# A change to a kernel

A Trainium2 kernel in Tile. Each change is traced through the code before it is run; then its result is given, and at the end why.

## The inputs

From the reference program:

~~~python
D_MODEL = 1024
BATCH = 1
SEQ = 512
DEPTH = 2
N_MIXERS = 4
EPS = 1e-6
Q_BLOCK = 128
D_FF = 4 * D_MODEL
DSA_HEADS = 8
DSA_HEAD_DIM = D_MODEL // DSA_HEADS
IDX_HEADS = 8
IDX_DIM = 64
TOPK_MAX = 256
DSA_IN = 3 * D_MODEL + IDX_HEADS * IDX_DIM + IDX_DIM + IDX_HEADS
CONV_WIDTH = 31
MLA_HEADS = 16
MLA_Q_LORA = 384
MLA_KV_LORA = 256
MLA_NOPE = 64
MLA_ROPE = 32
MLA_V = 64
ROPE_THETA = 10000.0
MLA_IN = MLA_Q_LORA + MLA_KV_LORA + MLA_ROPE
GDN_HEADS = 8
GDN_DK = 128
GDN_DV = 128
GDN_CONV = 4
GDN_CHUNK = 64
GDN_HK = GDN_HEADS * GDN_DK
GDN_HV = GDN_HEADS * GDN_DV
GDN_IN = 2 * GDN_HK + 2 * GDN_HV + 2 * GDN_HEADS
_first_inputs = first_inputs
_narrow_inputs = first_inputs
N_EVEN = (DEPTH + 1) // 2
N_ODD = DEPTH // 2
NORM_EPS = 1e-6
RG_WIDTH = D_MODEL
RG_HEADS = 8
RG_HEAD_DIM = RG_WIDTH // RG_HEADS
RG_CONV = 4
RG_C = 8.0
RG_CONV_LEFT = 2
SC_WIDTH = D_MODEL
SC_CONV = 3
SC_CONV_LEFT = 1
EVEN_IN = 2 * RG_WIDTH + 4 * SC_WIDTH
EVEN_MIX = RG_WIDTH + SC_WIDTH
def setup_inputs(seed=0):
    out = dict(first_inputs(seed))
    for name, value in second_inputs(seed + 1).items():
        if name != "x":
            out[name + "_2"] = value
    return out
def setup_inputs(seed=0):
    import zlib
    import numpy as np
    out = dict(_drawn_inputs(seed))
    spreads = {}
    factors = {'even_norm_post_2': 2.693,
     'rg_conv_b_2': 8.0,
     'rg_gate_b_2': 8.0,
     'odd_norm_post_2': 3.616,
     'gla_norm_g_2': 3.165}
    for name, (base, spread) in spreads.items():
        noise = np.random.default_rng([zlib.crc32(name.encode()), seed]).standard_normal(out[name].shape)
        drawn = base * np.exp(spread * noise) if base else spread * noise
        out[name] = __import__('jax').numpy.asarray(drawn.astype(out[name].dtype))
    for name, factor in factors.items():
        out[name] = (out[name] * factor).astype(out[name].dtype)
    return out
~~~

## The kernel

This version passes the check below. Parts that the changes do not touch are left out, as marked.

~~~python
from contextlib import ExitStack
import concourse.bass as bass
import concourse.tile as tile
from concourse import mybir
from concourse._compat import with_exitstack
F32 = mybir.dt.float32
F32R = mybir.dt.float32r
U32 = mybir.dt.uint32
AF = mybir.ActivationFunctionType
ALU = mybir.AluOpType
PSUM = bass.MemoryType.PSUM
P = 128
NT = 512
# ... lines 14 to 18 left out
TAPS = 31
# ... lines 20 to 24 left out
for _m in range(8):
    XZ.append(("z", _m))
    if _m < 5:
        XZ.append(("x", _m + 3))
VEC = {}
_n = 0
for _name, _w in (
    ("gmix", 16), ("gmlp", 16), ("gfin", 8), ("bpw1", 16), ("bdw", 8),
    ("lng", 8), ("lnb", 8), ("bpw2", 8), ("epre", 8), ("epost", 8), ("rcw", 32), ("rcb", 8),
    ("rgb", 32), ("rlam", 16), ("scw", 24), ("opre", 8), ("opost", 8), ("bgl", 8), ("glg", 2),
    ("ikg", 1), ("ikb", 1), ("wtap", 8 * TAPS),
):
    VEC[_name] = _n
    _n += _w
# ... lines 39 to 45 stand in the diff
    ctx.enter_context(tc.manual_schedule())
    const = ctx.enter_context(tc.tile_pool(name="const", bufs=1))
    stage = ctx.enter_context(tc.tile_pool(name="stage", bufs=1))
    ring = ctx.enter_context(tc.tile_pool(name="ring", bufs=1))
    big = ctx.enter_context(tc.tile_pool(name="big", bufs=1))
    ps = ctx.enter_context(tc.tile_pool(name="ps", bufs=1, space=PSUM))
    R = 3
    AHEAD = 4
    RGH, XAB, DCH, HDH, TKH, FIN = 0.7, 6, 2, 1.3, 1.5, 0.8
    PQ = 2
    XCUTS, WCUTS = [(0, 1), (1, 2), (2, 4), (4, 6), (6, 8)], {1: 256, 2: 512, 4: 768, 6: 1024}
    HEAT, NHEAT = 128, 10
# ... lines 58 to 63 left out
    def psum(tag, name):
        n = {"mm": 3, "a": 2, "b": 2, "c": 1}[tag]
        return ps.tile([P, NT], F32, tag=tag, name=name, bufs=n)
    st = {"split": 0, "dma": 0, "lo": [dve], "own": None, "credit": 0.0, "rot": 0}
    staged, ready = {}, {}
    def dma_to(p):
        while st["dma"] <= min(p, NCH - 1):
            j = st["dma"]
            t = stage.tile([P, 1024], F32, tag="stg", name="stg", bufs=AHEAD)
            nc.sync.dma_start(t, wall[j])
            staged[j] = t
            st["dma"] += 1
    def slot(pool_, n):
        return [pool_.tile([P, 1024], F32R, tag=t, name=t, bufs=n) for t in ("whi", "wlo")]
    def split_to(i):
        while st["split"] <= min(i, NCH - 1):
            c = st["split"]
            dma_to(c + AHEAD - 1)
            src = staged.pop(c)
            own = st["own"](c) if st["own"] else None
            hi, lo = own or slot(ring, R)
            eng = st["lo"][c % len(st["lo"])]
            act.activation(hi, src, AF.Copy)
            eng.tensor_tensor(out=lo, in0=src, in1=hi, op=ALU.subtract)
            ready[c] = (hi, lo)
            st["split"] += 1
# ... lines 90 to 95 left out
    bg = []
    WAIT = 1
    def step(n=1.0):
        if n == "all":
            for g in list(bg):
                try:
                    next(g)
                except StopIteration:
                    bg.remove(g)
            return
        st["credit"] += n
        while st["credit"] >= 1.0 and bg:
            for g in list(bg):
                try:
                    if next(g) == WAIT:
                        continue
                    st["credit"] -= 1.0
                    bg.remove(g)
                    bg.insert(st["rot"], g)
                except StopIteration:
                    bg.remove(g)
# ... lines 117 to 119 left out
        if not bg:
            st["credit"] = 0.0
    def drain():
        while bg:
            step()
    def mac(o, hi, lo, k, w, xh, xl, first, last, ns=slice(0, NT)):
        pe.matmul(o, lhsT=hi[:, w], rhs=xh[:, k, ns], start=first, stop=False)
        pe.matmul(o, lhsT=hi[:, w], rhs=xl[:, k, ns], start=False, stop=False)
        pe.matmul(o, lhsT=lo[:, w], rhs=xh[:, k, ns], start=False, stop=last)
    def chunk(o, xh, xl, hook=0, wt=None, ks=range(KD), ns=slice(0, NT)):
        hi, lo = wt or weights()
        for k in ks:
            mac(o, hi, lo, k, slice(k * P, (k + 1) * P), xh, xl, k == 0, k == KD - 1, ns)
            if k % 2 and hook:
                step(hook)
    HALVES = [slice(0, 64), slice(64, P)]
    HT = [slice(0, NT // 2), slice(NT // 2, NT)]
    def kouter2(xh, xl, lag, feed, after, tick=lambda: None, finish=None):
# ... lines 138 to 140 left out
        def part(half, k, n):
            hi, lo = wp[k]
            w = slice((n % 2) * 256, (n % 2) * 256 + 256)
            mac(outs[half][n // 2][:, w], hi, lo, k, slice(n * P, (n + 1) * P), xh, xl, k == 0 and n % 2 == 0, k == KD - 1 and n % 2 == 1, HT[half])
# ... lines 145 to 166 left out
    nc.sync.dma_start(vec[:, :NEED], vecs[:, :NEED])
    def V(name, i=0, n=1):
        o = VEC[name] + i
        return vec[:, o:o + n]
    warm = const.tile([P, 1], F32, name="warm")
    dve.memset(warm, 0.0)
    act.activation(warm, warm, AF.Copy)
# ... lines 174 to 176 left out
    w01 = [stage.tile([P, 1024], F32, tag="stg", name="stg", bufs=AHEAD) for c in range(2)]
    at = 0
    for k0, k1 in XCUTS:
        nc.sync.dma_start(h[:, k0:k1, :], xT[:, k0:k1, :])
        if k1 in WCUTS:
            for c in range(2):
                nc.sync.dma_start(w01[c][:, at:WCUTS[k1]], wall[c][:, at:WCUTS[k1]])
            at = WCUTS[k1]
    st["dma"] = 2
# ... lines 186 to 194 left out
    onesc = const.tile([P, 1], F32, name="onesc")
    dve.memset(onesc, 1.0 / 1024)
    eps = const.tile([P, 1], F32, name="eps")
    dve.memset(eps, EPS)
    nc.sync.dma_start(vec[:, NEED:], vecs[:, NEED:])
    dma_to(AHEAD - 1)
    rs2 = const.tile([P, NT], F32, name="rs2")
# ... lines 202 to 206 left out
    def operand(k, g, ts=slice(0, NT), eng=dve):
        act.activation(XH[:, k, ts], h[:, k, ts], AF.Copy, scale=g)
        if eng is pool:
            t = tmp("hg")
            pool.tensor_scalar(t[:, ts], h[:, k, ts], g, None, op0=ALU.mult)
            pool.tensor_tensor(out=XL[:, k, ts], in0=t[:, ts], in1=XH[:, k, ts], op=ALU.subtract)
        else:
            dve.scalar_tensor_tensor(XL[:, k, ts], h[:, k, ts], g, XH[:, k, ts].bitcast(F32), op0=ALU.mult, op1=ALU.subtract)
    def add_sq(k, src, acc, scale=1.0, eng=pool):
        if k == 0:
            act.activation(acc, src, AF.Square, scale=scale)
        else:
            t = tmp("sq")[:, :src.shape[-1]]
            act.activation(t, src, AF.Square, scale=scale)
            eng.tensor_tensor(out=acc, in0=acc, in1=t, op=ALU.add)
# ... lines 222 to 226 left out
    def spread(dst, cols, js=range(4), tag="c"):
        b = psum(tag, "spread")
        for j in js:
            pe.transpose(b[:, j * P:(j + 1) * P], cols[:, j:j + 1].to_broadcast([P, P]), ident)
        s = slice(js[0] * P, (js[-1] + 1) * P)
        act.activation(dst[:, s], b[:, s], AF.Copy)
    def small(name):
        return const.tile([P, 4], F32, tag="small", name=name, bufs=6)
    def rsqrt_cols(dst, src):
        s = small("sd")
        n = src.shape[-1]
        act.activation(s[:, :n], src, AF.Sqrt, bias=eps)
        dve.reciprocal(dst, s[:, :n])
    rc = const.tile([P, 4], F32, name="rc")
    def stats(acc):
        m = psum("c", "mean")
        means(m, acc, 0, onesc)
# ... lines 244 to 247 left out
    def split(dh, dl, src):
        act.activation(dh, src, AF.Copy)
        dve.tensor_tensor(out=dl, in0=src, in1=dh, op=ALU.subtract)
    with ExitStack() as d1:
# ... lines 252 to 263 left out
        at = 0
        for k in range(KD):
            operand(k, V("gmix", k))
            if k + 1 in WCUTS:
                ws = slice(at, WCUTS[k + 1])
                for c in range(2):
                    act.activation(w2[c][0][:, ws], w01[c][:, ws], AF.Copy)
                    dve.tensor_tensor(out=w2[c][1][:, ws], in0=w01[c][:, ws], in1=w2[c][0][:, ws], op=ALU.subtract)
                at = WCUTS[k + 1]
        cur[0] = st["split"] = 2
# ... lines 274 to 290 left out
        for m in range(1, 4):
            first.append(psum("mm" if m < 2 else "a", "qi"))
            chunk(first[-1], XH, XL)
            if m == 1:
                st["lo"] = [pool]
# ... lines 296 to 301 left out
        def qsplit(m):
            for i, (a, b) in enumerate((HALVES, HALVES[::-1])):
                act.activation(qi[a, 2 * m + i, :], qf[a, m, :], AF.Copy)
                dve.tensor_tensor(out=qi[b, 2 * m + i, :], in0=qf[a, m, :], in1=qi[a, 2 * m + i, :].bitcast(F32), op=ALU.subtract)
        def prep():
            yield
            act.activation(rT, rc, AF.Copy)
# ... lines 309 to 311 left out
            act.activation(wiT, pt.rearrange("p (j c) -> p j c", j=4)[:, :, 64:72], AF.Copy, scale=8 ** -0.5 * 64 ** -0.5)
# ... lines 313 to 318 left out
            dve.tensor_tensor(out=d[0:64], in0=kw[0:64], in1=mu[0:64], op=ALU.subtract)
# ... lines 320 to 330 left out
            for j in range(4):
                pe.transpose(rb[0:64, j * P:(j + 1) * P], ri[:, j:j + 1].to_broadcast([P, 64]), ident)
            dve.tensor_tensor(out=d[0:64], in0=d[0:64], in1=rb[0:64], op=ALU.mult)
            dve.tensor_scalar(d[0:64], d[0:64], V("ikg")[0:64], V("ikb")[0:64], op0=ALU.mult, op1=ALU.add)
            for a in HALVES:
                act.activation(kiH[a], d[0:64], AF.Copy)
            for a in HALVES:
                dve.tensor_tensor(out=kiL[a], in0=d[0:64], in1=kiH[0:64].bitcast(F32), op=ALU.subtract)
# ... lines 339 to 343 left out
        def index(j):
            w = (j + 1) * P
            for hh in range(8):
                a = HALVES[hh % 2]
# ... lines 348 to 368 left out
        bg.extend(index(j) for j in range(1, 4))
# ... lines 370 to 373 left out
        for g in range(2):
            acc = [psum("mm", "v0"), psum("mm", "v1"), psum("a", "v2"), psum("a", "v3")]
            for c in range(4):
                hi, lo = weights()
# ... lines 378 to 489 left out
    def mlp(after, halves=False):
# ... lines 491 to 545 left out
    with ExitStack() as e:
        cp = e.enter_context(tc.tile_pool(name="conv", bufs=1))
# ... lines 548 to 666 left out
        def lin_half(m, o, ts=slice(0, NT), half=None):
# ... lines 668 to 670 left out
            if not half and m >= DIRECT:
                ud.append(cp.tile([P, TAPS - 1 + NT], F32, tag="u", name="u", bufs=4))
# ... lines 673 to 741 left out
        for c in range(10):
# ... lines 743 to 750 left out
            wait.append((lin_half if c % 2 else gate_half, m, o))
            if c >= 2:
                while wait:
# ... lines 754 to 802 left out
    with ExitStack() as e:
# ... lines 804 to 811 left out
        gp = e2.enter_context(tc.tile_pool(name="rg", bufs=1))
        def softplus_neg():
            lam = V("rlam", 0, 16)
            al = gp.tile([P, 16], F32, name="al")
            act.activation(al, lam, AF.Abs)
            ex = gp.tile([P, 16], F32, name="ex")
            act.activation(ex, al, AF.Exp, scale=-1.0)
            de = gp.tile([P, 16], F32, name="de")
            dve.tensor_scalar(de, ex, 2.0, None, op0=ALU.add)
            dve.reciprocal(de, de)
            s = gp.tile([P, 16], F32, name="s1")
            dve.tensor_tensor(out=s, in0=ex, in1=de, op=ALU.mult)
            s2 = gp.tile([P, 16], F32, name="s2")
            dve.tensor_tensor(out=s2, in0=s, in1=s, op=ALU.mult)
            pl = gp.tile([P, 16], F32, name="pl")
            dve.memset(pl, 1.0 / 19)
            for n in (17, 15, 13, 11, 9, 7, 5, 3, 1):
                dve.tensor_tensor(out=pl, in0=pl, in1=s2, op=ALU.mult)
                dve.tensor_scalar(pl, pl, 1.0 / n, None, op0=ALU.add)
            dve.tensor_tensor(out=pl, in0=pl, in1=s, op=ALU.mult)
            mn = gp.tile([P, 16], F32, name="mn")
            dve.tensor_scalar(mn, lam, -1.0, 0.0, op0=ALU.mult, op1=ALU.max)
            dve.scalar_tensor_tensor(cx, pl, 2.0, mn, op0=ALU.mult, op1=ALU.add)
            dve.tensor_scalar(cx, cx, 8.0, None, op0=ALU.mult)
            dve.tensor_scalar(ncx, cx, -1.0, None, op0=ALU.mult)
        def comb_a():
            m = psum("c", "mean")
            means(m, sacc, 0, onesc)
            means(m, sacc2, 4, onesc)
# ... lines 841 to 848 left out
        def comb_b():
            spread(rs2, comb["r2"])
            spread(rs, rc, tag="b")
            pool.tensor_tensor(out=rq, in0=rs2, in1=rs2, op=ALU.mult)
        xas, zas, gw = {}, set(), {}
        def gate_split():
            t = gw.pop("st")
            wh = gp.tile([P, 1024], F32R, tag="gwh", name="gwh", bufs=1)
            wl = gp.tile([P, 1024], F32R, tag="gwl", name="gwl", bufs=1)
            act.activation(wh, t, AF.Copy)
            pool.tensor_tensor(out=wl, in0=t, in1=wh, op=ALU.subtract)
            gw["w"] = (wh, wl)
        def gate_load(g):
            t = gp.tile([P, 1024], F32, tag="gst", name="gst", bufs=1)
            nc.sync.dma_start(t, gwall[g])
            gw["st"] = t
        def rg(m):
            while m not in xas:
                yield
            xa = xas.pop(m)
            u = gp.tile([P, NT], F32, tag="ua", name="ua", bufs=2)
            w0 = VEC["rcw"] + m * 4
            dve.tensor_scalar(u, xa[:, 0:NT], vec[:, w0:w0 + 1], V("rcb", m), op0=ALU.mult, op1=ALU.add)
            for k in range(1, 4):
                dve.scalar_tensor_tensor(u, xa[:, k:k + NT], vec[:, w0 + k:w0 + k + 1], u, op0=ALU.mult, op1=ALU.add)
            yield
            uh = gp.tile([P, NT], F32R, tag="uah", name="uah", bufs=2)
            ul = gp.tile([P, NT], F32R, tag="ual", name="ual", bufs=2)
# ... lines 877 to 881 left out
            for d in range(2):
                for g in range(2):
                    q = (m % 2) * 4 + d * 2 + g
                    w = slice(q * P, (q + 1) * P)
# ... lines 886 to 889 left out
                    s = gp.tile([P, NT], F32, tag="ri", name="ri", bufs=5)
                    act.activation(s, o, AF.Sigmoid, bias=V("rgb", m * 4 + d * 2 + g))
# ... lines 892 to 897 left out
            while m not in zas:
# ... lines 899 to 903 left out
            for d in range(2):
                t = gp.tile([P, NT], F32, tag="th", name="th", bufs=2)
                act.activation(t, si[d, 0], AF.Tanh, scale=cx[:, 2 * m + d:2 * m + d + 1])
                th.append(t)
                pool.tensor_tensor(out=si[d, 1], in0=si[d, 1], in1=u, op=ALU.mult)
            yield
            for d in range(2):
                a = gp.tile([P, NT], F32, tag="aa", name="aa", bufs=2)
                act.activation(a, si[d, 0], AF.Exp, scale=ncx[:, 2 * m + d:2 * m + d + 1])
                act.activation(si[d, 0], a, AF.Square)
                dve.scalar_tensor_tensor(th[d], si[d, 0], 1.0, th[d], op0=ALU.add, op1=ALU.mult)
                aa.append(a)
            yield
            for d in range(2):
                act.activation(th[d], th[d], AF.Sqrt)
                dve.tensor_tensor(out=th[d], in0=si[d, 1], in1=th[d], op=ALU.mult)
                hh = gp.tile([P, NT], F32, tag="hh", name="hh", bufs=2)
                if d == 0:
                    dve.tensor_tensor_scan(hh, aa[d], th[d], 0.0, op0=ALU.mult, op1=ALU.add)
                else:
                    dve.tensor_tensor_scan(hh[:, ::-1], aa[d][:, ::-1], th[d][:, ::-1], 0.0, op0=ALU.mult, op1=ALU.add)
                hs.append(hh)
                yield
            pool.tensor_tensor(out=hs[0], in0=hs[0], in1=hs[1], op=ALU.add)
# ... lines 928 to 930 left out
        def do_xa(m):
            o = psum("mm", "xa")
            chunk(o, XH, XL, hook=RGH)
            xaw.append((m, o))
# ... lines 935 to 940 left out
            if m >= 2:
                if m == 2:
                    comb_b()
                while xaw:
                    put_xa(*xaw.pop(0))
        xaw = []
        def put_xa(m, o):
            xa = gp.tile([P, NT + 3], F32, tag="xa", name="xa", bufs=XAB)
            pool.memset(xa[:, 0:2], 0.0)
            pool.memset(xa[:, NT + 2:], 0.0)
            dve.tensor_tensor(out=xa[:, 2:NT + 2], in0=o, in1=rs2, op=ALU.mult)
            xas[m] = xa
            bg.append(rg(m))
        def do_za(m):
            o = psum("mm" if m else "a", "za")
            chunk(o, XH, XL, hook=RGH)
            dve.tensor_tensor(out=sz[:, m, :], in0=o, in1=rs2, op=ALU.mult)
            zas.add(m)
        for kind, m in XZ:
            (do_xa if kind == "x" else do_za)(m)
        for m in range(8):
# ... lines 962 to 964 left out
            act.activation(gcs, o, AF.Copy)
# ... lines 966 to 976 left out
            for k in (1, 2):
                dve.scalar_tensor_tensor(cv, cpad[:, k:k + NT], vec[:, w0 + k:w0 + k + 1], cv, op0=ALU.mult, op1=ALU.add)
            pool.tensor_tensor(out=cv, in0=cv, in1=rs2, op=ALU.mult)
# ... lines 980 to 990 left out
            dve.tensor_tensor(out=z, in0=o, in1=rs2, op=ALU.mult)
# ... lines 992 to 1000 left out
            dve.scalar_tensor_tensor(h[:, m, :], h[:, m, :], V("gfin", m), rs, op0=ALU.mult, op1=ALU.mult)
        acc = yb
        for m in range(8):
            o = psum("mm", "wob")
            chunk(o, XH, XL, hook=2 if m < 2 else 0)
            act.activation(acc[:, m, :], o, AF.Copy)
# ... lines 1007 to 1016 left out
        def add_a(m, o, ts):
            a = acc[:, m, ts]
            dve.tensor_tensor(out=a, in0=o, in1=a, op=ALU.add)
            add_sq(m, a, sacc[:, ts], eng=dve if m == 7 else pool)
        wts = {}
        for m in range(5):
            if m == 3:
                c0 = cur[0] - 3
                b0 = st["split"]
                st["own"] = lambda c: slot(wp2, 2) if (c - b0) % 5 < 2 and c < c0 + 16 else None
                st["lo"] = [pool]
# ... lines 1028 to 1030 left out
            add_a(m, o, slice(0, NT))
        def norm_a(half):
            js = range(2 * half, 2 * half + 2)
            mt = psum("b", "mean")
            means(mt, sacc, 0, onesc, js)
# ... lines 1036 to 1038 left out
        def next_x(m, ts):
            t = tmp("yn")
            dve.scalar_tensor_tensor(t[:, ts], acc[:, m, ts], V("epost", m), rs[:, ts], op0=ALU.mult, op1=ALU.mult)
            dve.tensor_tensor(out=h[:, m, ts], in0=h[:, m, ts], in1=t[:, ts], op=ALU.add)
        def next_op(m, ts):
            operand(m, V("opre", m), ts)
            add_sq(m, h[:, m, ts], sacc[:, ts])
        fed = [0, 0]
        def feed(half, k):
            while fed[half] <= min(k + 1, KD - 1):
# ... lines 1049 to 1055 left out
        for half in range(2):
            for m in range(5, 8):
# ... lines 1058 to 1060 left out
                hi, lo = wts[m]
                for k in range(KD):
                    mac(o[:, :NT // 2], hi, lo, k, slice(k * P, (k + 1) * P), BH, BL, k == 0, k == KD - 1, HT[half])
# ... lines 1064 to 1071 left out
        eo = ctx.enter_context(ExitStack())
        odd = {}
        def after(half, k, outs):
# ... lines 1075 to 1082 left out
            if half and k == 5:
                act.activation(*(w.rearrange("p (k c) -> p k c", k=KD)[:, :, 96:] for w in ready[c0 + 8 + 8]), AF.Copy)
            if half and k == KD - 2:
                st["own"] = None
                st["lo"] = [dve]
                e.close()
                odd["op"] = eo.enter_context(tc.tile_pool(name="odd", bufs=1))
                odd["e2"] = ExitStack()
                odd["gp"] = odd["e2"].enter_context(tc.tile_pool(name="gla", bufs=1))
                odd["qs"] = [ExitStack(), ExitStack()]
                for i in (1, 0):
                    qp = odd["qs"][i].enter_context(tc.tile_pool(name=f"qk{i}", bufs=1, side="right"))
# ... lines 1095 to 1097 left out
        def tick():
            tk.append(1)
# ... lines 1100 to 1104 left out
        def raw(half, outs):
            for q in range(4):
                dst = odd[q % 2][0][:, 2 * (q // 2):2 * (q // 2) + 2, HT[half]]
                src = outs[half][q].rearrange("p (a b) -> p a b", a=2)
                if q % 2:
                    dve.tensor_copy(dst, src)
                else:
                    act.activation(dst, src, AF.Copy)
        raw(1, kouter2(XH, XL, 3, feed, after, tick))
    with eo as e:
        op, e2, gp = odd["op"], odd["e2"], odd["gp"]
        tmp_pool[:] = [op, 6]
        vS = gp.tile([P, 4, 1024], F32, name="vS2")
        def qkt(hd, back, key):
            return odd[hd // 2][back][:, 2 * key + hd % 2, :]
        lrT = sacc2
# ... lines 1121 to 1132 stand in the diff
            pool.memset(mf, 1.0)
# ... lines 1134 to 1139 stand in the diff
        ones256 = gp.tile([P, 1], F32, name="ones256")
        pool.memset(ones256, 1.0 / 256)
        lro = psum("mm", "lr")
        hi, lo = weights()
        for k in range(KD):
            ks = slice(k * P, (k + 1) * P)
            if k:
                pe.matmul(lro[0:96], lhsT=hi[:, k * P:k * P + 96], rhs=XL[:, k, :], start=False, stop=False)
            pe.matmul(lro, lhsT=hi[:, ks], rhs=XH[:, k, :], start=k == 0, stop=k == KD - 1)
# ... lines 1149 to 1156 stand in the diff
        E = {}
# ... lines 1158 to 1165 stand in the diff
            dve.tensor_tensor(out=lrT, in0=lro, in1=rs, op=ALU.mult)
            act.activation(lrs, lrT, AF.Copy)
            dve.tensor_tensor(out=lrs[32:64], in0=lrT[32:64], in1=lrs[32:64].bitcast(F32), op=ALU.subtract)
            for hd in range(4):
                for key in range(2):
                    t = qkt(hd, 0, key)
# ... lines 1172 to 1219 stand in the diff
            live.append(hd)
            U = {}
            for d in range(2):
                qt, kt = E[hd, d]
                s = psum("b", "gsc")
                for p in range(4):
                    pp = slice(p * P, (p + 1) * P)
                    pe.matmul(s[:, pp], lhsT=kt[:, pp], rhs=qt[:, pp], start=True, stop=True)
                dve.copy_predicated(Sm[d], mk[d], s.rearrange("p (a b) -> p a b", a=4))
            Sc = hp.tile([P, 4, P], F32, tag="Sc", name="Sc", bufs=2)
            pool.tensor_tensor(out=Sc, in0=Sm[0], in1=Sm[1], op=ALU.add)
            yield
            while kb:
                yield WAIT
            kb.append(hd)
            order = [list(range(3)), list(range(3, 0, -1))]
            kts = []
            for d in range(2):
                kt = E[hd, d][1]
                t = psum("b", "ktT")
                for p in order[d]:
                    pp = slice(p * P, (p + 1) * P)
                    pe.transpose(t[:, pp], kt[:, pp], ident)
                k_ = hp.tile([P, NT], F32, tag="kTs", name="kTs", bufs=3)
                sl = slice(0, 3 * P) if d == 0 else slice(P, 4 * P)
                act.activation(k_[:, sl], t[:, sl], AF.Copy)
                kts.append(k_)
# ... lines 1247 to 1249 left out
            for i in range(3):
# ... lines 1251 to 1254 left out
                for d in range(2):
                    p = order[d][i]
                    gm = gam[hd, d]
# ... lines 1258 to 1261 left out
                    else:
                        q = order[d][i - 1]
                        dve.scalar_tensor_tensor(zt, Z[d], gm[:, q:q + 1], kd, op0=ALU.mult, op1=ALU.add)
                    Z[d] = zt
                    ut = hp.tile([P, 256], F32, tag="U", name="U", bufs=12)
                    act.activation(ut, zt, AF.Copy, scale=gm[:, p:p + 1])
                    U[d, p + 1 if d == 0 else p - 1] = ut
                if i == 2:
                    kb.clear()
                    kvd.append(hd)
                yield
            while busy:
                yield WAIT
            busy.append(hd)
# ... lines 1276 to 1279 left out
            for eh in range(2):
                o = psum("a", "go")
                ec = slice(hd * 256 + eh * P, hd * 256 + (eh + 1) * P)
                eu = slice(eh * P, (eh + 1) * P)
                for p in range(4):
                    pp = slice(p * P, (p + 1) * P)
                    pe.matmul(o[:, pp], lhsT=vS[:, p, ec], rhs=Sc[:, p, :], start=True, stop=False)
                    if p > 0:
                        pe.matmul(o[:, pp], lhsT=U[0, p][:, eu], rhs=E[hd, 0][0][:, pp], start=False, stop=p == 3)
                    if p < 3:
                        pe.matmul(o[:, pp], lhsT=U[1, p][:, eu], rhs=E[hd, 1][0][:, pp], start=False, stop=True)
                add_sq(eh, o, sq)
                os_.append(o)
# ... lines 1293 to 1306 left out
            while 2 * hd + 1 not in sr:
                yield WAIT
            on = []
            for eh in range(2):
                t = tmp("on")
                dve.scalar_tensor_tensor(t, os_[eh], V("glg", eh), ri, op0=ALU.mult, op1=ALU.mult)
                on.append(t)
            busy.clear()
            yield
            for eh in range(2):
                m = 2 * hd + eh
                (dve if hd == 3 else pool).tensor_tensor(out=sr[m], in0=on[eh], in1=sr[m], op=ALU.mult)
                done.append(m)
            yield
        done = []
        kvd = []
        busy = []
        kb = []
# ... lines 1325 to 1331 stand in the diff
                hi, lo = weights()
                for kk in range(2):
                    k = 2 * c + kk
                    wh = hi[:, kk * 512:(kk + 1) * 512]
                    wl = lo[:, kk * 512:(kk + 1) * 512]
                    for t in range(4):
                        xs = slice(t * P, (t + 1) * P)
                        pe.matmul(acc[t], lhsT=XH[:, k, xs], rhs=wh, start=k == 0, stop=False)
                        pe.matmul(acc[t], lhsT=XH[:, k, xs], rhs=wl, start=False, stop=False)
                        pe.matmul(acc[t], lhsT=XL[:, k, xs], rhs=wh, start=False, stop=k == KD - 1)
                    step(DCH)
            for t in range(4):
                dst = vS[:, t, g * 512:(g + 1) * 512]
                if t % 2:
                    dve.tensor_scalar(dst, acc[t], rT[:, t:t + 1], None, op0=ALU.mult)
                else:
                    act.activation(dst, acc[t], AF.Copy, scale=rT[:, t:t + 1])
        drain()
        st["lo"] = [dve]
        e3.close()
        e4 = ExitStack()
        hp = e4.enter_context(tc.tile_pool(name="heads", bufs=1))
        bg.extend(head(i) for i in range(4))
        st["rot"] = 1
        ready_k = []
        free_k = [-1]
        def tosplit():
            for m in range(8):
                while m not in done or free_k[0] < m:
                    yield WAIT
                split(XH[:, m, :], XL[:, m, :], sr[m])
                ready_k.append(m)
                yield
        def turn(m):
            t = psum("mm", "hT")
            for b in range(4):
                bs = slice(b * P, (b + 1) * P)
                pe.transpose(t[:, bs], h[:, m, bs], ident)
            act.activation(h[:, m, :], t, AF.Copy)
        for m in range(8):
            o = psum("mm", "r")
            hi, lo = weights()
            if m == 7:
                bg.insert(0, tosplit())
            for k in range(KD):
                mac(o, hi, lo, k, slice(k * P, (k + 1) * P), XH, XL, k == 0, k == KD - 1)
# ... lines 1378 to 1390 left out
        for g in range(2):
            nc.sync.dma_start(gob[g], opost[:, g * NT:(g + 1) * NT])
        def mac_t(o, wt, k, t, n=slice(0, NT)):
            hi, lo = wt
            w = slice((k % 2) * NT + n.start, (k % 2) * NT + n.stop)
            xs = slice(t * P, (t + 1) * P)
            pe.matmul(o, lhsT=XH[:, k, xs], rhs=hi[:, w], start=k == 0, stop=False)
            pe.matmul(o, lhsT=XH[:, k, xs], rhs=lo[:, w], start=False, stop=False)
# ... lines 1399 to 1403 left out
        for k in range(KD - 2):
            while k not in ready_k:
                step()
            if k == 1:
                while 3 not in done:
                    step()
                odd["qs"][0].close()
                lp = odd["qs"][0].enter_context(tc.tile_pool(name="late", bufs=1, side="right"))
                st["own"] = lambda c: slot(lp, 2) if c < w0 + 5 else None
# ... lines 1413 to 1417 left out
        while len(kvd) < 4:
            step()
        o0.append(psum("b", "wod"))
# ... lines 1421 to 1438 left out
        def partial(t, i):
            s = ssq[:, t, :]
            if i:
                dve.scalar_tensor_tensor(s[:, 0:1], s[:, i:i + 1], 1.0 / 1024, s[:, 0:1], op0=ALU.mult, op1=ALU.add)
            else:
                dve.tensor_scalar(s[:, 0:1], s[:, 0:1], 1.0 / 1024, EPS, op0=ALU.mult, op1=ALU.add)
        def fin(t, n, cuts):
            s = ssq[:, t, :]
            act.activation(s[:, n - 1:n], s[:, n - 1:n], AF.Sqrt, scale=1.0 / 1024, bias=s[:, 0:1])
            dve.reciprocal(s[:, 3:4], s[:, n - 1:n])
            for eng, b0, b1 in cuts:
                yt = yo[:, t, b0 * P:b1 * P].rearrange("p (a b) -> p a b", a=b1 - b0)
                ht = h[:, b0:b1, t * P:(t + 1) * P]
                if eng is dve:
                    dve.scalar_tensor_tensor(yt, yt, s[:, 3:4], ht, op0=ALU.mult, op1=ALU.add)
                else:
                    act.activation(yt, yt, AF.Copy, scale=s[:, 3:4])
                    pool.tensor_tensor(out=yt, in0=yt, in1=ht, op=ALU.add)
            for eng, b0, b1 in cuts:
                nc.sync.dma_start(out[:, t, b0 * P:b1 * P], yo[:, t, b0 * P:b1 * P])
        both = [(dve, 4, 8), (dve, 0, 4)]
# ... lines 1460 to 1467 left out
        fin(0, 2, both)
        for t in range(1, 3):
# ... lines 1470 to 1473 left out
            fin(t, 2, both)
        for i in range(2):
            o = psum("mm", "wod")
            ns = slice(i * 256, (i + 1) * 256)
# ... lines 1478 to 1484 left out
        for q in odd["qs"]:
            q.close()
def _dft():
    import numpy as np
    f = np.arange(NF)
    ang = lambda j: 2.0 * np.pi * ((np.asarray(j)[:, None] * f[None, :]) % WIN) / WIN
    t = np.zeros((P, NDFT), np.float64)
    s = ang(np.arange(WIN))
    t[:WIN, 0:P] = np.concatenate([np.cos(s), -np.sin(s)], axis=1)
    j = ang(np.arange(TAPS))
    t[:TAPS, P:2 * P] = np.concatenate([np.cos(j)] * 2, axis=1)
    t[:TAPS, 2 * P:3 * P] = np.concatenate([np.sin(j)] * 2, axis=1)
    c = np.where((f == 0) | (f == NF - 1), 1.0, 2.0)[:, None] / WIN
    i = ang(np.arange(STEP)).T
    t[:, 3 * P:3 * P + STEP] = np.concatenate([c * np.cos(i), -c * np.sin(i)])
    t[:, 3 * P + STEP:] = np.concatenate([-c * np.sin(i), -c * np.cos(i)])
    return t.astype(np.float32)
def _layout(a):
    import numpy as np
    f = lambda n: np.asarray(a[n], dtype=np.float32) if np.asarray(a[n]).dtype == np.float32 else np.asarray(a[n])
    chunks = []
    def cols(w, c0, c1):
        for c in range(c0, c1, P):
            chunks.append(w[:, c:c + P].reshape(KD, P, P).transpose(1, 0, 2).reshape(P, 1024))
    def rows(w, c0, c1):
        for c in range(c0, c1, 512):
            for k in range(0, KD, 2):
                chunks.append(w[k * P:(k + 2) * P, c:c + 512].reshape(2, P, 512).transpose(1, 0, 2).reshape(P, 1024))
# ... lines 1513 to 1518 left out
    cols(np.concatenate([w[:, 3584:3648]] + [w[:, 3648:3656]] * 8, axis=1), 0, P)
# ... lines 1520 to 1525 left out
    def krows(w):
        for k in range(KD):
            chunks.append(w[k * P:(k + 1) * P, :1024])
# ... lines 1529 to 1547 left out
    cols(np.concatenate([lr] * 4, axis=1), 0, P)
# ... lines 1549 to 1553 left out
    wall = np.ascontiguousarray(np.stack(chunks))
    vec = np.zeros((P, NVEC), np.float32)
    def put(name, v):
        v = np.asarray(v).reshape(-1, P).T
# ... lines 1558 to 1568 left out
    put("rcw", f("rg_conv_w_2")[0].reshape(4, KD, P).transpose(1, 0, 2))
    put("rcb", f("rg_conv_b_2")[0])
    put("rgb", f("rg_gate_b_2")[0].transpose(2, 0, 1, 3))
    put("rlam", f("rg_lambda_2")[0].reshape(2, KD, P).transpose(1, 0, 2))
    put("scw", f("sc_conv_w_2")[0].reshape(3, KD, P).transpose(1, 0, 2))
    put("opre", f("odd_norm_pre_2")[0])
    put("opost", f("odd_norm_post_2")[0])
    put("bgl", f("gla_b_gate_2")[0])
    put("glg", f("gla_norm_g_2")[0])
    vec[0:64, VEC["ikg"]] = f("dsa_idx_k_g")[0]
    vec[0:64, VEC["ikb"]] = f("dsa_idx_k_b")[0]
    put("wtap", f("conv_w_dw")[0].reshape(TAPS, KD, P).transpose(1, 0, 2))
    x = f("x")[0]
    gw = f("rg_gate_w_2")[0]
    wg = np.zeros((4, 2, 16, 2, 512), np.float32)
# ... lines 1584 to 1589 stand in the diff
        "gwall": np.ascontiguousarray(np.stack([gw[:, :, 2 * g:2 * g + 2].transpose(3, 2, 0, 1, 4).reshape(P, 1024) for g in range(4)])),
        "vecs": vec,
        "opost": np.ascontiguousarray(np.broadcast_to(f("odd_norm_post_2")[0].reshape(1, 1024), (P, 1024))),
# ... lines 1593 to 1598 stand in the diff
    import concourse.bacc as _bacc
    import concourse.tile as _tile
    from concourse import mybir as _mybir
    from concourse.bass_utils import run_bass_kernel_spmd as _run
    arrays = _layout(inputs)
    nc = _bacc.Bacc("TRN2", target_bir_lowering=False, num_devices=1)
    args = {n: nc.dram_tensor(n, a.shape, _mybir.dt.from_np(a.dtype), kind="ExternalInput").ap() for n, a in arrays.items()}
    args["out"] = nc.dram_tensor("out", (P, 4, 1024), F32, kind="ExternalOutput").ap()
    with _tile.TileContext(nc) as tc:
        tile_model(tc, **args)
    r = _run(nc, [arrays], core_ids=[0])
    y = r.results[0]["out"]
    return _np.ascontiguousarray(y.transpose(1, 0, 2)).reshape(1, NT, KD * P)
~~~

## The check

Each version is built for the chip and then run in the instruction-level simulator with its race detector on. The run must end, and the outputs must be finite and agree with the reference within bounds. A version can fail by a data race, a semaphore race, a deadlock, NaN or inf, wrong values, a read of memory that it has not written, or a refusal by the build. The simulator fills memory that was never written with NaN and refuses most reads of bytes that still belong to an earlier tile. Tile gives a tile its slot at its first write; tiles of one tag take their slots in the order in which the code first writes them, while other ready work may be reordered; a deadlock over slots is found when the kernel is built.

## Change 1, to the kernel above

~~~diff
--- before.py
+++ after.py
@@ -39,7 +39,7 @@
 NVEC = _n
 NEED = 16
 @with_exitstack
-def tile_model(ctx, tc, xT, wall, gwall, vecs, opost, wglr, wdw, dft, out):
+def tile_model(ctx, tc, xT, wall, gwall, vecs, opost, wglr, bglr, wdw, dft, out):
     nc = tc.nc
     act, dve, pool, pe = nc.scalar, nc.vector, nc.gpsimd, nc.tensor
     NCH = wall.shape[0]
@@ -1121,12 +1121,14 @@
         rT = gp.tile([P, 4], F32, name="rT2")
         e3 = ExitStack()
         dec = e3.enter_context(tc.tile_pool(name="dec", bufs=1))
-        wgf = dec.tile([P, 2, NT], F32, name="wgf")
-        nc.sync.dma_start(wgf, wglr)
-        rst = rs2
-        pool.memset(rst, 1.0)
-        pool.memset(rst.rearrange("p (a b) -> p a b", a=4)[:, :, 0:1], 0.0)
+        wgf = [dec.tile([P, NT], F32, tag="ex", name="ex", bufs=8) for d in range(2)]
+        for d in range(2):
+            nc.sync.dma_start(wgf[d], wglr[:, d, :])
+        bgf = rs2
+        nc.sync.dma_start(bgf, bglr)
         mk = []
+        cum = []
+        MID, END = (63, 64), (127, 0)
         Sm = []
         for d in range(2):
             mf = gp.tile([P, P], F32, name=f"mf{d}")
@@ -1134,6 +1136,11 @@
             s = 1 if d == 0 else -1
             pool.affine_select(mf, mf, pattern=[[s, P]], compare_op=ALU.is_ge, fill=0.0, base=0, channel_multiplier=-s)
             mk.append(mf.bitcast(U32)[:, None, :].to_broadcast([P, 4, P]))
+            t = dec.tile([P, P], F32, name=f"cum{d}")
+            c = mf[:, MID[d]:MID[d] + 1]
+            pool.tensor_tensor(out=t, in0=mf, in1=c.to_broadcast([P, P]), op=ALU.subtract)
+            pool.tensor_copy(t[:, MID[d]:MID[d] + 1], c)
+            cum.append(t)
             t = gp.tile([P, 4, P], F32, name=f"Sm{d}")
             pool.memset(t, 0.0)
             Sm.append(t)
@@ -1149,8 +1156,15 @@
             if not k:
                 pe.matmul(lro[0:96], lhsT=hi[:, 0:96], rhs=XL[:, k, :], start=False, stop=False)
         wg = dec.tile([P, 2, NT], F32R, name="wg")
-        act.activation(wg, wgf, AF.Copy)
-        dve.tensor_tensor(out=wg[64:96], in0=wgf[64:96], in1=wg[64:96].bitcast(F32), op=ALU.subtract)
+        for d in range(2):
+            act.activation(wg[:, d, :], wgf[d], AF.Copy)
+            dve.tensor_tensor(out=wg[64:96, d, :], in0=wgf[d][64:96], in1=wg[64:96, d, :].bitcast(F32), op=ALU.subtract)
+        bgr = dec.tile([P, NT], F32R, name="bgr")
+        act.activation(bgr, bgf, AF.Copy)
+        for a in (32, 96):
+            dve.tensor_tensor(out=bgr[a:a + 32], in0=bgf[a:a + 32], in1=bgr[a:a + 32].bitcast(F32), op=ALU.subtract)
+        one = dec.tile([P, P], F32R, name="one")
+        act.activation(one, onesc.to_broadcast([P, P]), AF.Copy, scale=1024.0)
         stats(sacc)
         act.activation(rT, rc, AF.Copy)
         GA = 1.0 / 16
@@ -1158,8 +1172,6 @@
         gam = {}
         qs = 128 ** -0.5
         lrs = dec.tile([P, NT], F32R, name="lrs")
-        nb = dec.tile([P, 8], F32, name="nb")
-        pool.tensor_scalar(nb, V("bgl", 0, 8), -1.0, None, op0=ALU.mult)
         la, ex = {}, {}
         def decays():
             spread(rs, rc)
@@ -1172,48 +1184,47 @@
                     pool.tensor_tensor(out=t, in0=t, in1=rs, op=ALU.mult)
             yield
             yield
-            both = [(hd, d) for hd in range(4) for d in (1, 0)]
-            for hd, d in both:
+            tiles = [(t, d) for t in range(4) for d in (1, 0)]
+            for t, d in tiles:
                 z = psum("b", "z")
-                pe.matmul(z, lhsT=wg[:, d, hd * P:(hd + 1) * P], rhs=lrs, start=True, stop=True)
-                b = V("bgl", d * 4 + hd)
-                az = dec.tile([P, NT], F32, name=f"ex{hd}{d}")
-                t = dec.tile([P, NT], F32, name=f"la{hd}{d}")
-                dve.tensor_scalar(t, z, b, 0.0, op0=ALU.add, op1=ALU.min)
-                dve.scalar_tensor_tensor(az, t, 2.0, z, op0=ALU.mult, op1=ALU.subtract)
-                act.activation(az, az, AF.Exp, bias=nb[:, d * 4 + hd:d * 4 + hd + 1])
-                la[hd, d], ex[hd, d] = t, az
-                yield
-            for hd, d in both:
-                c, l = ex[hd, d], la[hd, d]
-                act.activation(c, c, AF.Ln, bias=1.0)
-                dve.tensor_tensor(out=l, in0=l, in1=c, op=ALU.subtract)
-                if d == 0:
-                    dve.tensor_tensor_scan(c, rst, l, 0.0, op0=ALU.mult, op1=ALU.add)
-                else:
-                    dve.tensor_tensor_scan(c[:, ::-1], rst, l[:, ::-1], 0.0, op0=ALU.mult, op1=ALU.add)
-                C4 = c.rearrange("p (a b) -> p a b", a=4)
-                mid = C4[:, :, 63:64] if d == 0 else C4[:, :, 64:65]
-                tot = C4[:, :, 127:128] if d == 0 else C4[:, :, 0:1]
-                gm = gp.tile([P, 4], F32, name=f"gm{hd}{d}")
-                dve.tensor_tensor(out=gm, in0=tot[:, :, 0], in1=mid[:, :, 0], op=ALU.subtract)
-                if d == 0:
-                    dve.tensor_tensor(out=gm[:, 0:3], in0=gm[:, 0:3], in1=mid[:, 1:4, 0], op=ALU.add)
-                else:
-                    dve.tensor_tensor(out=gm[:, 1:4], in0=gm[:, 1:4], in1=mid[:, 0:3, 0], op=ALU.add)
-                gam[hd, d] = gm
-                dve.tensor_tensor(out=l.rearrange("p (a b) -> p a b", a=4), in0=C4, in1=mid.to_broadcast([P, 4, P]), op=ALU.subtract)
-                yield
-            for hd, d in both:
-                c, l = ex[hd, d], la[hd, d]
-                dst = qkt(hd, d, 0), qkt(hd, d, 1)
-                act.activation(gam[hd, d], gam[hd, d], AF.Exp, scale=GA)
-                act.activation(c, l, AF.Exp, scale=GA)
-                act.activation(l, l, AF.Exp, scale=-GA)
-                dve.scalar_tensor_tensor(dst[0], qkt(hd, 0, 0), qs, c, op0=ALU.mult, op1=ALU.mult)
-                pool.tensor_tensor(out=dst[1], in0=qkt(hd, 0, 1), in1=l, op=ALU.mult)
-                E[hd, d] = dst
-                yield
+                pe.matmul(z, lhsT=lrs[:, t * P:(t + 1) * P], rhs=wg[:, d, :], start=True, stop=False)
+                pe.matmul(z, lhsT=one[HALVES[d], :], rhs=bgr[HALVES[d], :], start=False, stop=True)
+                az = dec.tile([P, NT], F32, tag="ex", name="ex", bufs=8)
+                l = dec.tile([P, NT], F32, name=f"la{t}{d}")
+                act.activation(az, z, AF.Abs)
+                dve.tensor_scalar(l, z, -1.0, 0.0, op0=ALU.mult, op1=ALU.max)
+                act.activation(az, az, AF.Exp, scale=-1.0)
+                la[t, d], ex[t, d] = l, az
+                yield
+            for i, (t, d) in enumerate(tiles):
+                act.activation(ex[t, d], ex[t, d], AF.Ln, bias=1.0)
+                dve.tensor_tensor(out=la[t, d], in0=la[t, d], in1=ex[t, d], op=ALU.add)
+                if i % 2:
+                    yield
+            for hd in range(4):
+                for d in (1, 0):
+                    c = psum("a", "cum")
+                    for t in range(4):
+                        pe.matmul(c[:, t * P:(t + 1) * P], lhsT=la[t, d][:, hd * P:(hd + 1) * P], rhs=cum[d], start=True, stop=True)
+                    C4 = c.rearrange("p (a b) -> p a b", a=4)
+                    mid, end = slice(MID[d], MID[d] + 1), slice(END[d], END[d] + 1)
+                    here, there = (slice(0, 3), slice(1, 4))[::1 if d == 0 else -1]
+                    gm = gp.tile([P, 4], F32, name=f"gm{hd}{d}")
+                    act.activation(gm, C4[:, :, end].rearrange("p a b -> p (a b)"), AF.Copy)
+                    dve.tensor_tensor(out=gm[:, here], in0=gm[:, here], in1=C4[:, there, MID[d]], op=ALU.add)
+                    gam[hd, d] = gm
+                    eq = dec.tile([P, NT], F32, tag="ex", name="ex", bufs=8)
+                    ek = dec.tile([P, NT], F32, tag="ex", name="ex", bufs=8)
+                    act.activation(eq, c, AF.Exp, scale=-GA)
+                    act.activation(ek, c, AF.Exp, scale=GA)
+                    act.activation(gm, gm, AF.Exp, scale=-GA)
+                    dve.memset(eq.rearrange("p (a b) -> p a b", a=4)[:, :, mid], 1.0)
+                    pool.memset(ek.rearrange("p (a b) -> p a b", a=4)[:, :, mid], 1.0)
+                    dst = qkt(hd, d, 0), qkt(hd, d, 1)
+                    dve.scalar_tensor_tensor(dst[0], qkt(hd, 0, 0), qs, eq, op0=ALU.mult, op1=ALU.mult)
+                    pool.tensor_tensor(out=dst[1], in0=qkt(hd, 0, 1), in1=ek, op=ALU.mult)
+                    E[hd, d] = dst
+                    yield
         def head(hd):
             while len(live) == 2:
                 yield WAIT
@@ -1325,7 +1336,6 @@
         live = []
         sr = {}
         bg.append(decays())
-        st["lo"] = [pool]
         for g in range(2):
             acc = [psum(t, f"v{i}") for i, t in enumerate(("mm", "b", "b", "c") if g else ("mm", "mm", "a", "a"))]
             for c in range(4):
@@ -1584,6 +1594,9 @@
     for d in range(2):
         wg[:, d, :, d] = f("gla_w_gate_lr_2")[0][d]
     wg = wg.reshape(P, 2, 512)
+    bg = np.zeros((2, 2, 32, 512), np.float32)
+    bg[:, :, 0] = f("gla_b_gate_2")[0].reshape(2, 1, 512)
+    bg = bg.reshape(P, 512)
     return {
         "xT": np.ascontiguousarray(x.T.reshape(KD, P, NT).transpose(1, 0, 2)),
         "wall": wall,
@@ -1593,6 +1606,7 @@
         "wdw": np.ascontiguousarray(f("conv_w_dw")[0]),
         "dft": _dft(),
         "wglr": wg,
+        "bglr": bg,
     }
 def kernel(**inputs):
     import numpy as _np
~~~

### Trace

1. Hunks in order.
 - Signature: a new DRAM argument `bglr`.
 - Setup: `wgf` becomes two `[P, NT]` tiles of tag "ex" (bufs=8). `bgf = rs2` receives a DMA. `rst` and its memsets go.
 - Mask loop: adds `cum{d}`, a `[P, P]` F32 tile, made on pool from `mf`.
 - After `lro`: `wg` is split per d. `bgr` and `one` (both F32R) are new.
 - `nb` goes.
 - `decays`: z becomes token-major on tag "b", with a second matmul for the bias. `ex` holds the exponentials and `la{t}{d}` the logs. Prefix sums move to PE in PSUM tag "a". `gm`, `eq` and `ek` are derived from that bank.
 - `st["lo"] = [pool]` goes before the v loop.
 - Host: `bg` of shape (2,2,32,512) is passed as `bglr`.

2. Host bias and `bgr`. Partition = 64d + 32s + r, and only r = 0 is nonzero. For d=0 that is rows 0 and 32; for d=1, rows 64 and 96. `bgr` is the rounded copy, and rows 32..63 and 96..127 are replaced by `bgf - bgr`, so row 0 plus row 32 gives the full bias. `one` is 1/1024 scaled by 1024.0, which is 1. The K=64 matmul over `HALVES[d]` adds b to every token. The shape is [128,512] on both sides of the DMA, and `rs2` is written by that DMA before `bgr` reads it. The later `spread` writes `rs`, not `rs2`. Values close.

3. z matmul. lhsT is `lrs[:, t*P:(t+1)*P]` (K=128, M=128 tokens) and rhs is `wg[:, d, :]` (N=512, one bank). start=True comes first, then the bias with start=False, stop=True. The bits set by the first make the second add. Do the two use different row tiles in one bank? The first covers rows 0..127, and for d=1 the second covers 64..127. The Trainium skill's PSUM page reports collisions between different row tiles of one tiling mode. A full-array matmul shares sub-arrays with the second, and the page says matmuls start and complete in program order. That leaves a small residual doubt, not a finding.

4. Sign and formula. `l = max(-z, 0)` and `az = exp(-|z|)`, then `Ln(1+az)` is added: l = -logsigmoid(z). Formerly l was +logsigmoid, and the later scales are flipped (`eq` uses -GA, `ek` uses GA, `gm` uses -GA). Consistent.

5. `cum`. For d=0, s=1: `mf[j,i]` = 1 for i ≥ j. Column 63 is c (1 for j ≤ 63), so t = mf - c gives C_i - C_63, and column 63 is overwritten with c, giving C_63. For d=1, mf = 1 for j ≥ i and MID = 64, the mirror case. `gm` takes the end column: 127 (d=0) or 0 (d=1), which is tot - mid, then adds column MID of block `there`. d=0: here 0:3, there 1:4; d=1: here 1:4, there 0:3. Both equal the removed code's slices. The mid columns of `eq` and `ek` are set to 1.0 = exp(0), after the Exp. Correct. Operands are F32 from SBUF into one bank in four 128-column slices, each start and stop, with nothing accumulated across slices. No pool instruction touches PSUM.

6. The rearrange `C4[:, :, end].rearrange("p a b -> p (a b)")` merges a 4-long dim of step 128 with a size-1 dim. It is a legal pattern of four elements at step 128. How the library merges it is not printed.

7. Tag "ex", 8 slots. wgf0 and wgf1 take two, az0..az5 the other six. az6 and az7 need wgf0 and wgf1, whose last readers (the wg copy and the subtraction) come earlier. eq0 and ek0 need az0 and az1, read last in the Ln loop, traced earlier. Sixteen eq/ek tiles follow with each pair consumed in its own trip. No cycle. Space in `dec` per partition: `wgf` -4096, ex and la unchanged at 32 KiB, `bgr` +2048, `one` +512, two `cum` +1024, `nb` gone. It shrinks.

8. PSUM tags against the v loop. For g=0, `acc` is ("mm","mm","a","a"), and tag "a" has 2 buffers, so both are held from c=0 until evacuation. g=1 uses ("mm","b","b","c"). `decays` takes "c" for `spread`, "b" for z and now "a" for `cum`. Can a `cum` tile be asked for while g=0 still holds both "a" buffers?

9. Count of segments of `decays`, one per credit:
 - next 1: spread, lrT, lrs, qk scaling. next 2: empty.
 - next 3 to 10: the eight z tiles.
 - next 11 to 14: the Ln loop, yielding at i = 1, 3, 5, 7.
 - next 15: `cum` for hd=0, d=1. next 16: hd=0, d=0.

 Credits: `step(DCH)` with DCH = 2 stands inside `for kk in range(2)`, inside `for c in range(4)`. That is 8 calls, 16 credits in g=0. Credit starts from 0.0 if `bg` was empty (`if not bg: st["credit"] = 0.0`). With the one generator, each credit spends one `next`, and `decays` never yields WAIT. First trip (c=0, kk=0): nexts 1 and 2. Middle (c=2, kk=0, fifth call): nexts 9 and 10. Last (c=3, kk=1, eighth call): nexts 15 and 16. Lines 117 to 119 of `step` are left out; the printed ones give this count.

10. So nexts 15 and 16 run in the eighth call, after the last matmul of g=0 but before `for t in range(4): dst = vS[...]`. Could that be late enough? Traced order at that point:
 - PE: final v matmuls, then four `cum` matmuls writing a new "a" tile.
 - ACT: `act.activation(gm, C4...)`, Exp eq, Exp ek, Exp gm.
 - then evacuation: ACT t=0, DVE t=1, ACT t=2 (acc[2], "a"), DVE t=3 (acc[3], "a").

 The first `cum` matmul is the tile's first write and needs an "a" slot. The older one, acc[2], is released only after its last reader, the ACT copy at t=2. That copy stands on ACT behind the gm copy, which reads the `cum` bank and waits for the matmul. The cycle is: cum matmul → release of acc[2] → ACT copy t=2 → ACT gm copy → cum matmul.

11. Is acc[3] an escape? It is read by DVE at t=3, but DVE has ahead of it `dve.tensor_tensor(out=gm[:, here] ...)` of the same segment, which reads the `cum` bank too. The same cycle closes through DVE. The third "mm" buffer is of another tag.

12. Did the old body have this? Its nexts 11 to 16 were scans on SBUF tiles, with no PSUM request, and its z tiles on "b" were nexts 3 to 10, within g=0. So the removed code never asked for "a" here. The only escape is a scheduler hoisting the ready evacuations above the blocked segment; the kernel enters `tc.manual_schedule()`, which points to code order on each queue. Its exact freedom is not printed.

13. Other places. Removing `st["lo"] = [pool]` leaves the low-half subtraction on dve, as set by the earlier `st["lo"] = [dve]`; legal. In g=1 the "a" buffers are free, and "b" is no longer used by z.

14. Weighing. Arithmetic, masks, bias rows, ex slots and space close. The row-tile question and the rearrange are minor doubts. The slot cycle on PSUM tag "a" follows from 16 credits against 14 segments before the first `cum`, and is met when the kernel is built. The forecast is a deadlock over slots, with the chance of passing resting on reordering or on hidden lines of `step`.

Verdict before the run: it deadlocks (chance of passing: 30 in 100).

### Result

The version deadlocked.

~~~text
DeadlockException: Deadlock detected!
Tile stg_12945 (needed by I-12946, InstDMACopy from kernel.py::73) is waiting for a slot of tag 'stg' (without tag= or offset=, a tile's tag is its name) of pool 'stage' (bufs=4); all of that tag's slots are held by stg_12651, stg_12713, stg_12767, stg_12847.
Tile cum_12805 (needed by I-12806, InstMatmult from kernel.py::1208) is waiting for a slot of tag 'a' of pool 'ps' (bufs=2); all of that tag's slots are held by v2_12586, v3_12587.
If the tiles on a line above must be live at the same time, raise bufs= for their tag or give some of them another tag.
  line 1621, in kernel: with _tile.TileContext(nc) as tc:
~~~

## Trying a fix

Steps 9 to 11 found this fault: `cum_12805` wants tag 'a', whose two slots `v2_12586` and `v3_12587` hold. The `stg_12945` line is the load stream stopped behind it. A repair must keep the first `cum` segment beyond the sixteen credits of g=0.

~~~diff
--- before.py
+++ after.py
@@ -1200,6 +1200,5 @@
                 act.activation(ex[t, d], ex[t, d], AF.Ln, bias=1.0)
                 dve.tensor_tensor(out=la[t, d], in0=la[t, d], in1=ex[t, d], op=ALU.add)
-                if i % 2:
-                    yield
+                yield
             for hd in range(4):
                 for d in (1, 0):
~~~

Eight yields in the Ln loop move the first `cum` from next 15 to next 19, so g=0 ends at next 16, inside that loop. In g=1 tag 'a' is free, and the z tiles have left tag 'b' by next 10. All 26 segments fit in 32 credits. The margin is two segments; values, never checked so far, and the hidden lines of `step` are the remaining risk. Chance of passing: 86 in 100.

The patched version passed the check.

The run confirms that starting `cum` after the sixteen g=0 credits cures the slot cycle; the patched version was not run on a chip. The "must" is too strong: the code also allows other orders or tags, untested. The patch gives up the overlap of the first two `cum` segments with g=0 and spreads the `Ln` loop over eight turns. It leans on the count, so a larger `DCH` could bring the cycle back.

## Why change 1 failed

Where every slot of a tag is held and `tc.manual_schedule()` keeps code order on each queue, a generator may ask for another only once code that frees one of them has been written, if the readers of the new tile would stand ahead of that code on the same engines. The message names the request and both holders; the order of the readers and the evacuations comes from the code. The old body asked for no PSUM tile in those segments, since its scans ran on SBUF, and its z tiles used tag "b", which g=0 leaves free.

On a chip. The build stops while the instructions are being ordered, so no program exists and nothing reaches a chip.

The trace in hindsight. Steps 9, 10 and 11 hold and decided the case. The trace did not foresee the waiting 'stg' tile.

Step 9 relied on left-out lines of `step`, and step 12 on a guess about `tc.manual_schedule()`; the deadlock and the pass of the patched version agree with both as far as this case needs.

The patched version keeps the rearrange of step 6 and the "ex" ring of step 7, so the build and simulator accept them. It also keeps the two matmuls of step 3; a simulator pass does not settle the row-tile doubt for the chip.

To carry over. When work in a background generator moves to a PSUM tag that the foreground loop holds, count the generator's advances up to its first request and check that a slot of the tag is still free there, or that code evacuating a held tile is written before it. Check too whether those evacuations queue behind readers of the new tile.
